# A change to a kernel

A Trainium2 kernel in raw Bass. Each change is traced through the code before it is run; then its result is given, and at the end why.

## The inputs

From the reference program:

~~~python
D_MODEL = 1024
BATCH = 1
SEQ = 256
DEPTH = 2
CTX_LEN = 256
GRID_W = 64
N_MOD = 6
NA_HEADS = 8
NA_HEAD_DIM = 64
NA_WIDTH = NA_HEADS * NA_HEAD_DIM
WIN_R_MAX = 8
WIN_C = 16
QC_BLK = 16
KC_BLK = QC_BLK + WIN_C
DN_HEADS = 4
DN_HEAD_DIM = 128
DN_WIDTH = DN_HEADS * DN_HEAD_DIM
DN_CONV = 5
DN_CHUNK = 64
ROPE_BASE = 10000.0
SC_WIDTH = 512
SC_CONV = 3
N_BRANCH = 3
N_EXPERTS = 16
N_GROUPS = 4
EXPERTS_PER_GROUP = N_EXPERTS // N_GROUPS
TOP_K = 2
D_EXPERT = 512
EPS = 1e-6
NEG_INF = -1e30
P_SIZES = (3 * NA_WIDTH, 3 * DN_WIDTH, DN_WIDTH, 4 * DN_HEADS, 3 * SC_WIDTH, N_BRANCH * D_MODEL)
P_TOTAL = 3 * NA_WIDTH + 3 * DN_WIDTH + DN_WIDTH + 4 * DN_HEADS + 3 * SC_WIDTH + N_BRANCH * D_MODEL
kernel_name = "hybrid_natten_deltanet_shortconv_moe_dit"
_drawn_inputs = setup_inputs
def setup_inputs(seed: int = 0) -> dict:
    key = jax.random.key(seed)
    ks = jax.random.split(key, 32)
    f32 = jnp.float32
    nrm = lambda k, shape, scale: jax.random.normal(k, shape, f32) * scale
    dt = jnp.exp(jax.random.uniform(ks[14], (DEPTH, 2, DN_HEADS), f32, math.log(1e-3), math.log(1e-1)))
    return {
        'x': nrm(ks[0], (BATCH, SEQ, D_MODEL), 1.0),
        'c': nrm(ks[1], (BATCH, D_MODEL), 1.0),
        'ctx': nrm(ks[2], (BATCH, CTX_LEN, D_MODEL), 1.0),
        'c_ctx': nrm(ks[3], (D_MODEL,), 1.0),
        'w_ada': nrm(ks[4], (DEPTH, D_MODEL, N_MOD * D_MODEL), 0.5 * D_MODEL ** -0.5),
        'b_ada': nrm(ks[5], (DEPTH, N_MOD * D_MODEL), 0.02),
        'norm_mix_g': 1.0 + nrm(ks[6], (DEPTH, D_MODEL), 0.02),
        'norm_ffn_g': 1.0 + nrm(ks[7], (DEPTH, D_MODEL), 0.02),
        'w_in': nrm(ks[8], (DEPTH, D_MODEL, P_TOTAL), D_MODEL ** -0.5),
        'na_q_norm_g': 1.0 + nrm(ks[9], (DEPTH, NA_HEAD_DIM), 0.02),
        'na_k_norm_g': 1.0 + nrm(ks[10], (DEPTH, NA_HEAD_DIM), 0.02),
        'na_rpb': nrm(ks[11], (DEPTH, NA_HEADS, 2 * WIN_R_MAX - 1, 2 * WIN_C - 1), 0.1),
        'dn_conv_w': nrm(ks[12], (DEPTH, DN_CONV, 3 * DN_WIDTH), DN_CONV ** -0.5),
        'dn_a_log': jnp.log(jax.random.uniform(ks[13], (DEPTH, 2, DN_HEADS), f32, 1.0, 16.0)),
        'dn_dt_bias': dt + jnp.log(-jnp.expm1(-dt)),
        'dn_out_norm_g': 1.0 + nrm(ks[15], (DEPTH, DN_HEAD_DIM), 0.02),
        'sc_conv_w': nrm(ks[16], (DEPTH, SC_CONV, SC_WIDTH), SC_CONV ** -0.5),
        'w_branch_na': nrm(ks[17], (DEPTH, NA_WIDTH, D_MODEL), NA_WIDTH ** -0.5),
        'w_branch_dn': nrm(ks[18], (DEPTH, DN_WIDTH, D_MODEL), DN_WIDTH ** -0.5),
        'w_branch_sc': nrm(ks[19], (DEPTH, SC_WIDTH, D_MODEL), SC_WIDTH ** -0.5),
        'w_out': nrm(ks[20], (DEPTH, D_MODEL, D_MODEL), D_MODEL ** -0.5),
        'w_router': nrm(ks[21], (D_MODEL, N_EXPERTS), D_MODEL ** -0.5),
        'router_bias': nrm(ks[22], (N_EXPERTS,), 0.01),
        'moe_w_gate': nrm(ks[23], (DEPTH, N_EXPERTS, D_MODEL, D_EXPERT), D_MODEL ** -0.5),
        'moe_w_up': nrm(ks[24], (DEPTH, N_EXPERTS, D_MODEL, D_EXPERT), D_MODEL ** -0.5),
        'moe_w_down': nrm(ks[25], (DEPTH, N_EXPERTS, D_EXPERT, D_MODEL), D_EXPERT ** -0.5),
    }
def setup_inputs(seed=0):
    import zlib
    import numpy as np
    out = dict(_drawn_inputs(seed))
    spreads = {}
    factors = {'na_q_norm_g': 8.0, 'na_k_norm_g': 8.0, 'na_rpb': 32.328, 'dn_out_norm_g': 6.396}
    for name, (base, spread) in spreads.items():
        noise = np.random.default_rng([zlib.crc32(name.encode()), seed]).standard_normal(out[name].shape)
        drawn = base * np.exp(spread * noise) if base else spread * noise
        out[name] = jnp.asarray(drawn.astype(out[name].dtype))
    for name, factor in factors.items():
        out[name] = (out[name] * factor).astype(out[name].dtype)
    return out
~~~

## The kernel

This version passes the check below. Parts that the changes do not touch are left out, as marked.

~~~python
from contextlib import ExitStack
import numpy as np
# ... lines 3 to 8 stand in the diff
AX_X = mybir.AxisListType.X
P = 128
D_MODEL, SEQ, CTX_LEN, DEPTH = 1024, 256, 256, 2
GRID_W = 64
NA_HEADS, NA_D, DN_HEADS, DN_D = 8, 64, 4, 128
WIN_C, WIN_R_MAX = 16, 8
N_EXPERTS, N_GROUPS, D_EXPERT = 16, 4, 512
EPS = 1e-6
NEG_INF = -1e30
TOK = CTX_LEN + SEQ
KT = D_MODEL // P
NTT = TOK // P
RING = 6
CHUNK = 2048
NT = 54
# ... lines 24 to 34 left out
T_OT = 32
T_STATE = 44
# ... lines 37 to 47 stand in the diff
TILES_ADA, TILES_IN, TILES_MERGE, TILES_OUT, TILES_EXP = 24, 40, 48, 8, 4
TILES_LAYER = TILES_ADA + TILES_IN + TILES_MERGE + TILES_OUT + N_EXPERTS * TILES_EXP
# ... lines 50 to 55 stand in the diff
    t = TILES_LAYER * l
    for chunks, tiles, of in ((CHUNKS_ADA, TILES_ADA, lambda m: m), (CHUNKS_IN, TILES_IN, lambda m: 2 * m + 1),
                              (CHUNKS_MERGE, TILES_MERGE, lambda m: 8 * (m // 3) + (3, 5, 7)[m % 3]),
# ... lines 59 to 104 left out
    def __init__(self, sem, names, before=0):
        self.sem, self.names, self.seen = sem, names, 0
# ... lines 107 to 110 left out
    def next(self, name):
        assert self.names[self.seen] == name, (self.names[self.seen], name)
        self.seen += 1
        return self.sem
def build(nc, x, c, ctx, c_ctx, w_ada, b_ada, norm_mix_g, norm_ffn_g, w_in, na_q_norm_g, na_k_norm_g, na_rpb,
# ... lines 116 to 122 left out
    comb_rows = nc.dram_tensor("comb_rows", [DEPTH, N_EXPERTS, TOK], F32).ap()
    with ExitStack() as stack:
        def sb(name, shape, dt=F32):
            return stack.enter_context(nc.sbuf_tensor(name, shape, dt))
        def sem(name):
# ... lines 128 to 135 stand in the diff
        col_a = [sb(f"col_a{l}", [P, RA_N]) for l in range(DEPTH)]
        col_b = [sb(f"col_b{l}", [P, RB_N]) for l in range(DEPTH)]
        wab = [sb(f"wab{l}", [P, KT, 16]) for l in range(DEPTH)]
        alog = [sb(f"alog{l}", [P, 8]) for l in range(DEPTH)]
        dtb = [sb(f"dtb{l}", [P, 8]) for l in range(DEPTH)]
        rpb = T[0:NA_HEADS * 15, T_ROWS + 1, 0:P * DEPTH].rearrange("r (l c) -> r l c", l=DEPTH)
# ... lines 142 to 147 stand in the diff
        gdec = sb("gdec", [P, 2, NTT, 4])
        tmp_g = sb("tmp_g", [P, 3, NTT, 8])
        beta = sb("beta", [P, NTT, 8])
        negG = sb("negG", [P, 2, NTT, 4])
        ea = sb("ea", [P, 8])
# ... lines 153 to 162 stand in the diff
        flag = sb("flag", [P, 1], U32)
        bank = [stack.enter_context(nc.psum_tensor(f"bank{i}", [P, 512], F32)) for i in range(8)]
# ... lines 165 to 170 left out
        s_chunk = [sem(f"s_chunk{i}") for i in range(RING)]
        s_tile = [sem(f"s_tile{b}") for b in range(2)]
        s_taken = [sem(f"s_taken{b}") for b in range(2)]
# ... lines 174 to 179 stand in the diff
            links[name] += 1
            ins.then_inc(chain[name], 1)
            eng.wait_ge(chain[name], links[name])
        def line(name, names):
            return Line(sem(name), names)
        shared = {}
        def on(name, names):
            s_, before = shared[name] if name in shared else (sem(name), 0)
# ... lines 188 to 195 stand in the diff
            return tt >= 2 or l < DEPTH - 1
        CH = [[(j, d, (j if d == 0 else (1, 0, 3, 2)[j])) for j in range(4) for d in range(2)] for _ in range(1)][0]
# ... lines 198 to 210 left out
        for l in range(DEPTH):
            e = {}
            n = f"L{l}"
            t0 = 256 if l == DEPTH - 1 else 0
            e["t0"] = t0
# ... lines 216 to 225 stand in the diff
            e["sq"] = on("sq_act", list(range(20)))
            e["st"] = on("st_pe", list(range(20)))
            e["rt"] = on("rt_act", list(range(20)))
            e["nrm"] = on("nrm_dve", list(range(20)))
# ... lines 230 to 258 left out
            e["ra"] = line(n + "router_act", ["sig"])
            e["rd"] = on("router_dve", ["comb", "rk", "ov", "flag", "slots", "back"])
            e["oh"] = on("onehot_dve", list(range(N_EXPERTS)))
            e["ohp"] = line(n + "onehot_pe", list(range(N_EXPERTS)))
# ... lines 263 to 269 stand in the diff
            e["bt"] = line(n + "back_pe", list(range(2 * NTT)))
            e["bx"] = line(n + "back_x_dve", list(range(2 * NTT)))
            e["f_chunk"] = [sem(n + f"f_chunk{i}") for i in range(RING)]
# ... lines 273 to 278 left out
        def chunk_wait(eng, C0, i, per, s):
            assert per % RING == 0 or isinstance(i, int)
            if isinstance(i, int):
                q = C0 + per * i + s
                eng.wait_ge(s_chunk[q % RING], 16 * (q // RING + 1))
# ... lines 284 to 289 stand in the diff
        def _(sp):
            def load(C_, src, k):
                sp.dma_start(w_view(C_, k), src).then_inc(s_chunk[C_ % RING], 16)
            def room(C_):
                if C_ >= RING:
                    u = last_tile_of(C_ - RING)
                    sp.wait_ge(s_tile[u % 2], u // 2 + 1)
            for l in range(DEPTH):
# ... lines 298 to 302 left out
                with sp.Fori(1, CHUNKS_ADA // RING) as i:
                    for s in range(RING):
                        u = TILES_LAYER * l + s
                        sp.wait_ge(s_tile[u % 2], i * (RING // 2) + (u // 2 + 1 - RING // 2))
# ... lines 307 to 367 left out
        def _(pool):
# ... lines 369 to 388 left out
            pool.wait_ge(setup_dve.sem, setup_dve["rpbzero"])
            for l in range(DEPTH):
                pool.dma_start(rpb[:, l, 48:79], na_rpb[l].rearrange("h r c -> (h r) c")).then_inc(s_rpb, 16)
            pool.wait_ge(setup_dve.sem, setup_dve["rpb"])
# ... lines 393 to 395 left out
            for l in range(DEPTH):
# ... lines 397 to 423 left out
                        pool.wait_ge(dd.sem, dd[(j - 1, "S")])
# ... lines 425 to 453 left out
                for n_, tt in enumerate(range(e["t0"] // P, NTT)):
                    if n_ >= 2:
                        pool.wait_ge(e["bt"].sem, 2 * (n_ - 2) + 2)
                    for i in range(2):
                        t_ = T_GATHER + 4 * (n_ % 2) + 2 * i
# ... lines 459 to 475 left out
        def _(pe):
            mm = nc.tensor.matmul
            def tp(out_, in_):
                k = in_.shape[0]
                return nc.tensor.transpose(out_, in_, C[0:k, CA["ident"]][:, 0:k])
            def tile(U0, per, i, j, pairs):
                u = U0 + j
                b = u % 2
                if isinstance(i, int):
                    pe.wait_ge(s_taken[b], (u + per * i) // 2 + 1)
                else:
                    pe.wait_ge(s_taken[b], i * (per // 2) + (u // 2 + 1))
                n = len(pairs)
                for k, (a_, r_) in enumerate(pairs):
                    w_ = r_.shape[1]
                    last = mm(bank[b][:, TOK - w_:TOK], a_, r_, start=(k == 0), stop=(k == n - 1))
                last.then_inc(s_tile[b], 1)
            pe.wait_ge(s_const, 16)
            pe.wait_ge(s_xin, 16 * NTT)
            for k in range(KT):
                if k >= 6:
                    pe.wait_ge(setup_dve.sem, setup_dve[f"x{k - 6}"])
# ... lines 498 to 500 left out
            pe.wait_ge(s_rows, 16 * 12 * DEPTH)
            for i in range(2 * DEPTH):
                rows_, n = ((rows_a, RA_N), (rows_b, RB_N))[i % 2]
                if i >= 2:
# ... lines 505 to 511 stand in the diff
                q = CHUNKS_LAYER * l
                U = TILES_LAYER * l
# ... lines 514 to 533 stand in the diff
                        pe.wait_ge(e[w + "sq"].sem, e[w + "sq"][k])
                        last = mm(bk[:, :], cm("ones"), T[:, k, :], start=(k == 0), stop=(k == KT - 1))
                    last.then_inc(e[w + "ms"].next("ms"), 1)
                mean_square("n1", bank[3])
                pe.wait_ge(e["bias_ld"], 16 * 16)
                for i in range(6):
                    if i >= 4:
                        pe.wait_ge(e["biasm"].sem, e["biasm"][i - 4])
                    mm(bank[4 + i % 4][:, :], cm("flip"), T[:, T_BIAS + i, :], start=True, stop=True).then_inc(e["biasf"].next(i), 1)
                for k in range(KT):
                    pe.wait_ge(e["n1h"].sem, e["n1h"][k])
                with pe.Fori(0, 2) as i:
                    for s in range(6):
                        chunk_wait(pe, q, i, 6, s)
# ... lines 548 to 552 left out
                pe.wait_ge(s_small, 16 * (3 * DEPTH + 2))
# ... lines 554 to 558 left out
                def stat(n_, src, w_, cols):
                    pe.wait_ge(e["sq"].sem, e["sq"][n_])
                    if n_ >= 2:
                        pe.wait_ge(e["rt"].sem, e["rt"][n_ - 2])
                    mm(bank[4 + n_ % 2][:, cols], cm(w_), T[:, T_SQ + n_ % 2, cols], start=True, stop=True)\
                        .then_inc(e["st"].next(n_), 1)
                for s in range(8):
                    chunk_wait(pe, q, 0, 0, s)
# ... lines 567 to 648 left out
                            pe.wait_ge(dd.sem, dd[(j - 1, "S")])
# ... lines 650 to 734 left out
                pe.wait_ge(e["sc"].sem, 1)
# ... lines 736 to 763 left out
                for n_ in range(t0 // 64, 2 * NTT):
                    tt, hf = divmod(n_, 2)
# ... lines 766 to 776 left out
                for x_ in range(N_EXPERTS):
                    pe.wait_ge(e["oh"].sem, e["oh"][x_])
# ... lines 779 to 781 left out
                    last.then_inc(e["ohp"].next(x_), 1)
                pe.wait_ge(e["rd"].sem, e["rd"]["ov"])
                mm(bank[5][:, 256:257], cm("ones"), mx[:, 0, 0:1], start=True, stop=True).then_inc(e["rp"].next("flag"), 1)
                def rows_turned(i, x_, first):
                    if first:
                        pe.wait_ge(e["xg"][i], 16)
# ... lines 788 to 810 stand in the diff
                    pe.wait_ge(s_taken[1], p_ * 4 + (2 * i + U // 2 + 2))
# ... lines 812 to 824 stand in the diff
                with pe.Fori(0, N_EXPERTS // 2 - 1) as p_:
                    expert(p_, 0, False)
# ... lines 827 to 838 left out
                with pe.If(pe.value_load(flag[0:1, 0:1], min_val=0, max_val=1) > 0):
# ... lines 840 to 843 left out
                    with pe.Fori(0, N_EXPERTS) as x_:
                        for s in range(6):
                            pe.wait_ge(e["f_chunk"][s], x_ * 16 + 16)
                            if s == 4:
                                pe.wait_ge(e["f_hid"], x_ * 4 + 8)
                            for m in range(2 if s < 4 else 4):
                                j = 2 * s + m if s < 4 else 4 * s - 8 + m
                                pe.wait_ge(e["f_taken"][j % 2], x_ * 8 + (j // 2 + 1))
# ... lines 852 to 863 left out
        def _(act):
            sc = nc.scalar
            eps = C[:, CA["eps"]]
            act.wait_ge(setup_dve.sem, setup_dve["rows0"])
# ... lines 868 to 873 stand in the diff
                U = TILES_LAYER * l
                lat, full = slice(t0, TOK), slice(0, TOK)
                def taken(u, ins):
                    ins.then_inc(s_taken[u % 2], 1)
# ... lines 878 to 896 stand in the diff
                with act.Fori(0, 2) as i:
                    for j in range(12):
                        cols = lat if j < 4 else full
                        act.wait_ge(s_tile[j % 2], i * 6 + ((U + j) // 2 + 1))
                        taken(j, sc.activation(T[:, bass.ds(i * 12 + j, 1), cols].rearrange("p a b -> p (a b)"), bank[j % 2][:, cols], ACT.Copy))
                U += 24
                act.wait_ge(s_small, 16 * (3 * DEPTH + 2))
                sc.activation(ea[:], alog[l][:], ACT.Exp).then_inc(e["aba"].next("ea"), 1)
                act.wait_ge(e["abd"].sem, e["abd"]["x"])
                sc.activation(tmp_g[:, 1], tmp_g[:, 1], ACT.Exp).then_inc(e["aba"].next("e"), 1)
                act.wait_ge(e["aba"].sem, e["aba"]["e"])
                sc.activation(tmp_g[:, 1], tmp_g[:, 1], ACT.Ln, bias=1.0).then_inc(e["aba"].next("ln"), 1)
                sc.activation(beta[:], ab[:, :, 1, :], ACT.Sigmoid).then_inc(e["aba"].next("sig"), 1)
                def square(n_, src, cols):
                    if n_ >= 2:
                        act.wait_ge(e["st"].sem, e["st"][n_ - 2])
                    sc.activation(T[:, T_SQ + n_ % 2, cols], src, ACT.Square).then_inc(e["sq"].next(n_), 1)
                def root(n_, cols, n):
# ... lines 915 to 917 left out
                    sc.activation(T[:, T_RT + n_ % 2, cols], bank[4 + n_ % 2][:, cols], ACT.Sqrt, bias=eps, scale=1.0 / n)\
                        .then_inc(e["rt"].next(n_), 1)
                for j in range(16):
                    u = U + j
                    dst = T_U + j if j < 12 else T_Z + j - 12
                    if j == 8:
                        for i in range(12):
                            cols = lat if i < 4 else full
                            act.wait_ge(e["conv"].sem, e["conv"][i])
                            sc.activation(T[:, T_DQ + i, cols], T[:, T_DQ + i, cols], ACT.Silu).then_inc(e["silu"].next(i), 1)
# ... lines 928 to 943 left out
                        act.wait_ge(e["sc"].sem, 1)
                        act.wait_ge(e["biasm"].sem, 6)
                    act.wait_ge(e["tp"].sem, e["tp"][n_])
# ... lines 947 to 950 left out
                for n_ in range(N + 1):
# ... lines 952 to 960 left out
                    if n_ >= 1:
# ... lines 962 to 967 left out
                        sc.activation(T[:, T_PT + m_ % 2, 0:keys], bank[4 + m_ % 2][:, 0:keys], ACT.Copy).then_inc(e["aC"].next(m_), 1)
                for j, d, tt in CH:
# ... lines 970 to 974 left out
                    sc.activation(wt[1], bank[2 + 3 * d][:, :], ACT.Exp).then_inc(da.next((j, "eg")), 1)
                    sc.activation(wt[0], wt[0], ACT.Exp).then_inc(da.next((j, "DT")), 1)
# ... lines 977 to 981 left out
                for n_ in range(TILES_MERGE):
                    u = U + n_
                    r_, m_ = divmod(n_, 8)
                    act.wait_ge(s_tile[u % 2], u // 2 + 1)
                    if r_:
                        act.wait_ge(e["mgd"].sem, e["mgd"][4 * (r_ - 1) + m_ % 4])
                    if m_ < 4:
                        sc.activation(T[:, T_BR + m_, lat], bank[u % 2][:, lat], ACT.Copy).then_inc(s_taken[u % 2], 1)
                    else:
                        sc.activation(T[:, T_SG + m_ - 4, lat], bank[u % 2][:, lat], ACT.Sigmoid).then_inc(s_taken[u % 2], 1)
                U += TILES_MERGE + TILES_OUT
                act.wait_ge(s_taken[0], U // 2 + 1)
                act.wait_ge(s_taken[1], U // 2 + 1)
                squares("n2")
                act.wait_ge(e["rp"].sem, e["rp"]["logits"])
                sc.activation(rs[:, 0, t0 // P:, :], bank[4][:, 0:64].rearrange("p (t n) -> p t n", t=4)[:, t0 // P:, :], ACT.Sigmoid)\
                    .then_inc(e["ra"].next("sig"), 1)
# ... lines 999 to 1017 stand in the diff
                expert(N_EXPERTS // 2 - 1, 0, False)
                expert(N_EXPERTS // 2 - 1, 1, True)
                act.wait_ge(e["rd"].sem, e["rd"]["flag"])
                with act.If(act.value_load(flag[0:1, 0:1], min_val=0, max_val=1) > 0):
                    with act.Fori(0, N_EXPERTS) as x_:
                        for f in range(4):
                            j = (0, 1, 4, 5)[f]
                            act.wait_ge(e["f_tile"][j % 2], x_ * 8 + (j // 2 + 1))
                            act.wait_ge(e["f_hid"], x_ * 4 + (f + 1))
                            sc.activation(T[:, F_MSG + f, lat], bank[j % 2][:, lat], ACT.Silu).then_inc(e["f_taken"][j % 2], 1)
# ... lines 1028 to 1031 left out
        def _(dve):
            ve = nc.vector
            def lk(ins):
                link(dve, "dve", ins)
            ve.memset(zero_row[:], 0.0)
            ve.memset(rpb[:], 0.0).then_inc(setup_dve.next("rpbzero"), 1)
            dve.wait_ge(s_rpb, 16 * DEPTH)
            ve.tensor_scalar(rpb[:], rpb[:], 1.0 / NA_SCALE, None, ALU.mult).then_inc(setup_dve.next("rpb"), 1)
            for k in range(KT):
                dve.wait_ge(setup_pe.sem, setup_pe[f"x{k}"])
                ve.tensor_copy(X[:, k, :], bank[2 + k % 6][:, :]).then_inc(setup_dve.next(f"x{k}"), 1)
            for i in range(2 * DEPTH):
# ... lines 1044 to 1049 stand in the diff
                e = ev[l]
                t0 = e["t0"]
                U = TILES_LAYER * l
# ... lines 1053 to 1066 stand in the diff
                        for n_, (s0, v) in enumerate(segs_):
                            last = ve.tensor_scalar(H[:, k, s0:s0 + 256], H[:, k, s0:s0 + 256], gain[:, k, v:v + 1],
                                                    mod[:, sh_at + k, v:v + 1], ALU.mult, ALU.add)
                        last.then_inc(e[w + "h"].next(k), 1)
                norm("n1", 8, 0, RA_MIX, allsegs)
                for i in range(6):
                    dve.wait_ge(e["biasf"].sem, e["biasf"][i])
                    ve.tensor_tensor(T[:, T_BIAS + i, :].rearrange("p (n c) -> p n c", c=64), bank[4 + i % 4][:, :].rearrange("p (n c) -> p n c", c=64),
                                     C[:, CA["win"]].unsqueeze(1).broadcast_to([P, 8, 64]), ALU.add).then_inc(e["biasm"].next(i), 1)
# ... lines 1076 to 1104 left out
                def normed(n_, i_, cols, g, rope):
                    dve.wait_ge(e["rt"].sem, e["rt"][n_])
                    rt_ = T[:, T_RT + n_ % 2, cols]
                    lk(ve.reciprocal(rt_, rt_))
                    if rope:
                        dve.wait_ge(e["rot"].sem, e["rot"][n_ - 8])
                        dve.wait_ge(e["silu"].sem, e["silu"][11])
                        t_ = T[:, i_, 256:512]
# ... lines 1113 to 1146 left out
                for n_ in range(N + 2):
                    if n_ < N:
                        qt, h = items[n_]
                        keys = CTX_LEN if qt < 2 else TOK
                        b_ = bank[2 + n_ % 2]
                        dve.wait_ge(e["aS"].sem, e["aS"][n_])
                        if qt >= 2:
                            t_ = qt - 2
# ... lines 1155 to 1250 left out
                                ve.tensor_copy(v4(S), bk[1]).then_inc(dd.next((j, "S")), 1)
# ... lines 1252 to 1268 left out
                    dve.wait_ge(e["rt"].sem, e["rt"][n_])
# ... lines 1270 to 1275 left out
                for r_ in range(6):
                    hf, b = divmod(r_, 3)
# ... lines 1278 to 1332 left out
                ve.tensor_copy(pair[:, tr, :, 1], R_(7)).then_inc(e["rd"].next("comb"), 1)
# ... lines 1334 to 1336 left out
                ve.tensor_scalar(R_(3), R_(3), -1.0, None, ALU.add).then_inc(e["rd"].next("rk"), 1)
                dve.wait_ge(e["rd"].sem, e["rd"]["rk"])
                lk(ve.tensor_scalar(R_(4), R_(3), CAPACITY - 0.5, None, ALU.is_ge))
                ve.tensor_reduce(mx[:, 0, 0:1], rs[:, 4, tr, :].rearrange("p t n -> p (t n)"), AX_X, ALU.add).then_inc(e["rd"].next("ov"), 1)
                for x_ in range(N_EXPERTS):
                    if x_ >= 2:
                        dve.wait_ge(e["ohp"].sem, e["ohp"][x_ - 2])
                    oh_ = T[:, T_ONEHOT + x_ % 2, :].rearrange("p (t s) -> p t s", t=NTT)[:, tr]
                    ve.tensor_tensor(oh_, cm("iota").unsqueeze(1).broadcast_to([P, nt, P]), R_(3)[:, :, x_:x_ + 1].broadcast_to([P, nt, P]),
                                     ALU.is_equal).then_inc(e["oh"].next(x_), 1)
# ... lines 1347 to 1354 left out
                lk(ve.scalar_tensor_tensor(out=R_(5), in0=R_(1), scalar=1.0, in1=R_(2), op0=ALU.add, op1=ALU.mult))
                lk(ve.tensor_reduce(mx[:, 0:1, :].rearrange("p a b -> p (a b)")[:, 0:nt], R_(5), AX_X, ALU.max))
                ve.tensor_scalar(tok_slot[:, 0, tr], mx[:, 0, 0:nt], -1.0, float(ZERO_ROW), ALU.add, ALU.min)
                lk(ve.scalar_tensor_tensor(out=R_(5), in0=R_(2), scalar=-8.0 * ZERO_ROW, in1=R_(1), op0=ALU.mult, op1=ALU.add))
# ... lines 1359 to 1378 stand in the diff
                expert(N_EXPERTS // 2 - 1, 0, False)
                expert(N_EXPERTS // 2 - 1, 1, True)
                U += N_EXPERTS * TILES_EXP
                n_tt = NTT - t0 // P
                def both_added(n_):
                    dve.wait_ge(e["bg"][n_ % 2], 32 * (n_ // 2 + 1))
                    for hf in range(2):
                        if n_ >= 2:
                            dve.wait_ge(e["bt"].sem, 2 * (n_ - 2) + hf + 1)
                        t_ = T_GATHER + 4 * (n_ % 2) + hf
                        ve.tensor_tensor(T[:, t_, :], T[:, t_, :], T[:, t_ + 2, :], ALU.add).then_inc(e["bs"].sem, 1)
                both_added(0)
                for n_ in range(n_tt):
# ... lines 1392 to 1395 left out
                    for hf in range(2):
                        dve.wait_ge(e["bt"].sem, 2 * n_ + hf + 1)
# ... lines 1398 to 1453 left out
~~~

## The check

Each version is built for the chip and then run in the instruction-level simulator with its race detector on. The run must end, and the outputs must be finite and agree with the reference within bounds. A version can fail by a data race, a semaphore race, a deadlock, NaN or inf, wrong values, a read of memory that it has not written, or a refusal by the build. The simulator fills memory that was never written with NaN and refuses most reads of bytes that still belong to an earlier tile.

## Change 1, to the kernel above

~~~diff
--- before.py
+++ after.py
@@ -3,6 +3,7 @@
 import concourse.bass as bass
 from concourse import mybir
 F32 = mybir.dt.float32
+F32R = mybir.dt.float32r
 U32 = mybir.dt.uint32
 ALU = mybir.AluOpType
 ACT = mybir.ActivationFunctionType
@@ -37,11 +38,15 @@
 T_WORK = ((4, 5, 6, 7, 8, 9, 10, 11), (20, 21, 22, 23, 50, 51, 52, 53))
 T_MERGED = 12
 T_BR, T_SG = 4, 8
-T_ROWS, T_ROUTE = 10, 36
+T_ROWS = 10
+T_RCMP, T_PAIR, T_RS = 20, 21, 23
 T_MODROW = 24
 T_XROW, T_XT, T_MSG, T_HID, T_HT, T_Y = 0, 4, 8, 10, 12, 14
 T_HROW, T_GATHER = 24, 24
 T_ONEHOT = 18
+T_HI_ADA, N_HI_ADA = 12, 3
+T_HI_EXP, N_HI_EXP = 32, 4
+T_XT_LO, T_HT_LO = 48, 52
 F_HID, F_MSG, F_ACC, F_CB, F_COMBT = 0, 8, 12, 20, 22
 RA_B, RA_MIX, RA_FFN, RA_C, RA_N = 0, 48, 56, 64, 80
 RB_CONV, RB_SC, RB_OUT, RB_QG, RB_KG, RB_N = 0, 60, 72, 73, 74, 75
@@ -50,6 +55,7 @@
 CHUNKS_ADA, CHUNKS_IN, CHUNKS_MERGE, CHUNKS_OUT, CHUNKS_EXP = 24, 20, 18, 4, 6
 CAPACITY = P
 ZERO_ROW = N_EXPERTS * CAPACITY
+SPLIT_LAYER = CHUNKS_ADA + N_EXPERTS * CHUNKS_EXP
 CHUNKS_LAYER = CHUNKS_ADA + CHUNKS_IN + CHUNKS_MERGE + CHUNKS_OUT + N_EXPERTS * CHUNKS_EXP
 def last_tile_of(q):
     l, m = divmod(q, CHUNKS_LAYER)
@@ -128,8 +134,12 @@
             return stack.enter_context(nc.semaphore(name))
         X = sb("X", [P, KT, TOK])
         H = sb("H", [P, KT, TOK])
+        w_at = nc.sbuf_base
         W = sb("W", [P, RING, CHUNK])
+        W_R = nc.alloc_sbuf_tensor_at("W_R", [P, RING, CHUNK], F32R, offset=w_at)
+        t_at = nc.sbuf_base
         T = sb("T", [P, NT, TOK])
+        T_R = nc.alloc_sbuf_tensor_at("T_R", [P, NT, TOK], F32R, offset=t_at)
         C = sb("C", [P, NCONST])
         rows_a = [T[0:RA_N, T_ROWS, P * l:P * l + P] for l in range(DEPTH)]
         rows_b = [T[0:RB_N, T_ROWS, P * (2 + l):P * (3 + l)] for l in range(DEPTH)]
@@ -142,6 +152,7 @@
         wrt = sb("wrt", [P, KT, N_EXPERTS])
         rbias = sb("rbias", [P, N_EXPERTS])
         silu_c = sb("silu_c", [P, KT, 2])
+        silu_r = sb("silu_r", [P, KT, 4], F32R)
         mod = sb("mod", [P, 48, 2])
         gain = sb("gain", [P, KT, 2])
         ab = sb("ab", [P, NTT, 2, 8])
@@ -153,10 +164,10 @@
         zero_row = sb("zero_row", [1, P])
         glast = sb("glast", [P, 2, 4])
         mx = sb("mx", [P, 2, 4])
-        rs = T[:, T_ROUTE, :].rearrange("p (i t n) -> p i t n", i=8, t=NTT)
-        rcmp = T[:, T_ROUTE + 1, 0:256].rearrange("p (t g i j) -> p t g i j", t=NTT, g=N_GROUPS, i=4)
+        rs = T[:, T_RS, :].rearrange("p (i t n) -> p i t n", i=8, t=NTT)
+        rcmp = T[:, T_RCMP, 0:256].rearrange("p (t g i j) -> p t g i j", t=NTT, g=N_GROUPS, i=4)
         combT = T[0:N_EXPERTS, F_COMBT, :]
-        pair = T[:, T_ROUTE + 2, 0:128].rearrange("p (t n w) -> p t n w", t=NTT, n=N_EXPERTS)
+        pair = T[:, T_PAIR, 0:128].rearrange("p (t n w) -> p t n w", t=NTT, n=N_EXPERTS)
         slot_comb = sb("slot_comb", [P, N_EXPERTS])
         slot_tok = sb("slot_tok", [P, N_EXPERTS], U32)
         tok_slot = sb("tok_slot", [P, 2, NTT], U32)
@@ -174,6 +185,7 @@
         s_const, s_xin, s_rows, s_small, s_rpb, s_rpb_out, s_out = (sem(n) for n in (
             "s_const", "s_xin", "s_rows", "s_small", "s_rpb", "s_rpb_out", "s_out"))
         s_turned, s_store = sem("s_turned"), sem("s_store")
+        s_hi, s_lo = sem("s_hi"), sem("s_lo")
         chain = {n: sem(f"s_{n}_chain") for n in ("dve", "act", "pool")}
         links = {n: 0 for n in chain}
         def link(eng, name, ins):
@@ -188,8 +200,8 @@
             shared[name] = s_, before + len(names)
             return Line(s_, names, before)
         setup_pe = line("setup_pe", [f"x{i}" for i in range(8)] + [f"rows{i}" for i in range(2 * DEPTH)])
-        setup_dve = line("setup_dve", ["rpbzero", "rpb"] + [f"x{i}" for i in range(8)] + [f"rows{i}" for i in range(2 * DEPTH)])
-        setup_act = line("setup_act", ["silu_c"])
+        setup_dve = line("setup_dve", ["rpbzero", "rpb"] + [f"x{i}" for i in range(8)] + [f"rows{i}" for i in range(2 * DEPTH)] + ["silu_r"])
+        setup_act = line("setup_act", ["silu_c", "silu_hi"])
         def names_na(l):
             return [(qt, h) for qt in range(2 if l == DEPTH - 1 else 0, NTT) for h in range(NA_HEADS)]
         def need_o(l, tt):
@@ -216,10 +228,10 @@
             e["modr"] = line(n + "modrow_pe", ["mod"])
             e["mod"] = on("mod_dve", ["mod", "gain1", "gain2"])
             for w in ("n1", "n2"):
-                e[w + "sq"] = on(w + "sq_act", list(range(KT)))
-                e[w + "ms"] = line(n + w + "ms_pe", ["ms"])
-                e[w + "rt"] = line(n + w + "rt_act", ["rt"])
-                e[w + "h"] = on(w + "h_dve", list(range(KT)))
+                e[w + "sq"] = on("norm_sq_act", list(range(KT)))
+                e[w + "ms"] = on("norm_ms_pe", ["ms"])
+                e[w + "rt"] = on("norm_rt_act", ["rt"])
+                e[w + "h"] = on("norm_h_dve", list(range(KT)))
             e["ab"] = on("ab_pe", ["ab", "G"])
             e["abd"] = on("ab_dve", ["ab", "x", "beta_g", "negG"])
             e["aba"] = on("ab_act", ["ea", "e", "ln", "sig"])
@@ -263,7 +275,7 @@
             e["xg"] = [sem(n + f"xg{i}") for i in range(2)]
             e["xt"] = sem(n + "xt_pe")
             e["xca"], e["xcd"] = sem(n + "xc_act"), sem(n + "xc_dve")
-            e["ht"], e["hc"] = sem(n + "ht_pe"), sem(n + "hc_act")
+            e["ht"], e["hc"], e["hcd"] = sem(n + "ht_pe"), sem(n + "hc_act"), sem(n + "hc_dve")
             e["yst"] = [sem(n + f"yst{i}") for i in range(2)]
             e["bg"] = [sem(n + f"back{i}") for i in range(2)]
             e["bs"] = line(n + "back_dve", list(range(2 * NTT)))
@@ -284,6 +296,13 @@
             else:
                 q = C0 + s
                 eng.wait_ge(s_chunk[q % RING], i * (16 * per // RING) + 16 * (q // RING + 1))
+        def hi_view(C_, k, t_hi, n_hi):
+            b_ = t_hi + 4 * (C_ % n_hi)
+            return T_R[:, b_:b_ + 4, :].rearrange("p a b -> p (a b)").rearrange("p (k n) -> p k n", k=k)
+        def lo_view(C_, k):
+            return W_R[:, C_ % RING, :].rearrange("p (k n) -> p k n", k=k)
+        def flat(ap):
+            return ap.rearrange("p a b -> p (a b)")
         def w_view(C_, k):
             return W[:, C_ % RING, :].rearrange("p (k n) -> p k n", k=k)
         @block.sync
@@ -505,7 +524,7 @@
                     pe.wait_ge(setup_dve.sem, setup_dve[f"rows{i - 2}"])
                 tp(bank[i % 2][:, 0:n], rows_[i // 2]).then_inc(setup_pe.next(f"rows{i}"), 1)
             pe.wait_ge(setup_dve.sem, setup_dve[f"rows{2 * DEPTH - 1}"])
-            pe.wait_ge(setup_act.sem, 1)
+            pe.wait_ge(setup_dve.sem, setup_dve["silu_r"])
             for l in range(DEPTH):
                 e = ev[l]
                 t0 = e["t0"]
@@ -514,20 +533,23 @@
                 lat, full = slice(t0, TOK), slice(0, TOK)
                 if l:
                     pe.wait_ge(ev[l - 1]["x2"].sem, 1)
+                K = SPLIT_LAYER * l
                 with pe.Fori(0, CHUNKS_ADA // RING) as i:
                     for s in range(RING):
-                        chunk_wait(pe, q, i, RING, s)
+                        pe.wait_ge(s_lo, i * RING + (K + s + 1))
                         b = (U + s) % 2
                         pe.wait_ge(s_taken[b], i * (RING // 2) + ((U + s) // 2 + 1))
                         for k in range(KT):
-                            last = mm(bank[b][0:2, 0:256], silu_c[:, k, :], w_view(q + s, KT)[:, k, :], start=(k == 0), stop=(k == KT - 1))
+                            mm(bank[b][0:4, 0:256], silu_r[:, k, :], hi_view(q + s, KT, T_HI_ADA, N_HI_ADA)[:, k, :], start=(k == 0), stop=False)
+                            last = mm(bank[b][0:4, 0:256], silu_r[:, k, :], lo_view(q + s, KT)[:, k, :], start=False, stop=(k == KT - 1))
                         last.then_inc(s_tile[b], 1)
+                K += CHUNKS_ADA
                 q += CHUNKS_ADA
                 U += TILES_ADA
                 for b in range(2):
                     pe.wait_ge(s_taken[b], U // 2 + 1)
                 for i in range(48):
-                    last = tp(bank[2][:, 2 * i:2 * i + 2], T[0:2, T_MODROW + i // 4, P * (i % 4):P * (i % 4) + P])
+                    last = tp(bank[2][:, 4 * i:4 * i + 4], T[0:4, T_MODROW + i // 4, P * (i % 4):P * (i % 4) + P])
                 last.then_inc(e["modr"].next("mod"), 1)
                 def mean_square(w, bk):
                     for k in range(KT):
@@ -788,23 +810,24 @@
                         pe.wait_ge(e["hrc"].sem, 2 * NTT - t0 // 64)
                     else:
                         pe.wait_ge(e["xg"][i], (x_ - i) * 8 + 16)
-                        pe.wait_ge(e["xca"], x_)
                         pe.wait_ge(e["xcd"], x_)
                     for hf in range(2):
                         for k in range(4):
                             last = tp(bank[2 + hf][:, P * k:P * k + P], T[:, T_XROW + 2 * i + hf, P * k:P * k + P])
                         last.then_inc(e["xt"], 1)
                 def expert(p_, i, tail):
-                    xt = T[:, T_XT + 2 * i:T_XT + 2 * i + 2, :].rearrange("p a (k s) -> p (a k) s", k=4)
-                    pe.wait_ge(e["xca"], p_ * 2 + (i + 1))
+                    xt, xt_lo = (T_R[:, t_ + 2 * i:t_ + 2 * i + 2, :].rearrange("p a (k s) -> p (a k) s", k=4) for t_ in (T_XT, T_XT_LO))
                     pe.wait_ge(e["xcd"], p_ * 2 + (i + 1))
                     for t_ in range(2):
                         pe.wait_ge(s_taken[t_], p_ * 4 + (2 * i + (U + t_) // 2 + 1))
                         for c_ in range(2):
                             C_ = q + 6 * i + 2 * t_ + c_
-                            pe.wait_ge(s_chunk[C_ % RING], p_ * 32 + 16 * (C_ // RING + 1))
+                            pe.wait_ge(s_lo, p_ * 12 + (K + 6 * i + 2 * t_ + c_ + 1))
+                            w_hi, w_lo = hi_view(C_, 4, T_HI_EXP, N_HI_EXP), lo_view(C_, 4)
                             for k in range(4):
-                                last = mm(bank[t_][:, :], xt[:, 4 * c_ + k, :], w_view(C_, 4)[:, k, :], start=(c_ + k == 0), stop=(c_ + k == 4))
+                                mm(bank[t_][:, :], xt[:, 4 * c_ + k, :], w_hi[:, k, :], start=(c_ + k == 0), stop=False)
+                                mm(bank[t_][:, :], xt[:, 4 * c_ + k, :], w_lo[:, k, :], start=False, stop=False)
+                                last = mm(bank[t_][:, :], xt_lo[:, 4 * c_ + k, :], w_hi[:, k, :], start=False, stop=(c_ + k == 4))
                         last.then_inc(s_tile[t_], 1)
                     if not tail:
                         rows_turned(1 - i, p_ * 2 + (i + 1), False)
@@ -812,13 +835,17 @@
                     for k in range(4):
                         last = tp(bank[4 + i][:, P * k:P * k + P], T[:, T_HID + i, P * k:P * k + P])
                     last.then_inc(e["ht"], 1)
-                    pe.wait_ge(e["hc"], p_ * 2 + (i + 1))
+                    pe.wait_ge(e["hcd"], p_ * 2 + (i + 1))
                     for t_ in range(2):
                         C_ = q + 6 * i + 4 + t_
                         pe.wait_ge(s_taken[t_], p_ * 4 + (2 * i + (U + 2 + t_) // 2 + 1))
-                        pe.wait_ge(s_chunk[C_ % RING], p_ * 32 + 16 * (C_ // RING + 1))
+                        pe.wait_ge(s_lo, p_ * 12 + (K + 6 * i + 4 + t_ + 1))
+                        w_hi, w_lo = hi_view(C_, 4, T_HI_EXP, N_HI_EXP), lo_view(C_, 4)
                         for k in range(4):
-                            last = mm(bank[t_][:, :], T[:, T_HT + i, P * k:P * k + P], w_view(C_, 4)[:, k, :], start=(k == 0), stop=(k == 3))
+                            h_hi, h_lo = T_R[:, T_HT + i, P * k:P * k + P], T_R[:, T_HT_LO + i, P * k:P * k + P]
+                            mm(bank[t_][:, :], h_hi, w_hi[:, k, :], start=(k == 0), stop=False)
+                            mm(bank[t_][:, :], h_hi, w_lo[:, k, :], start=False, stop=False)
+                            last = mm(bank[t_][:, :], h_lo, w_hi[:, k, :], start=False, stop=(k == 3))
                         last.then_inc(s_tile[t_], 1)
                 rows_turned(0, 0, True)
                 pe.wait_ge(e["rd"].sem, e["rd"]["flag"])
@@ -868,6 +895,8 @@
             for v in range(2):
                 last = sc.activation(silu_c[:, :, v], col_a[0][:, RA_C + 8 * v:RA_C + 8 * v + 8], ACT.Silu)
             last.then_inc(setup_act.next("silu_c"), 1)
+            act.wait_ge(setup_act.sem, setup_act["silu_c"])
+            sc.activation(silu_r[:, :, 0:2], silu_c[:], ACT.Copy).then_inc(setup_act.next("silu_hi"), 1)
             for l in range(DEPTH):
                 e = ev[l]
                 t0 = e["t0"]
@@ -878,19 +907,28 @@
                 def squares(w):
                     for k in range(KT):
                         sc.activation(T[:, k, :], X[:, k, :], ACT.Square).then_inc(e[w + "sq"].next(k), 1)
-                    act.wait_ge(e[w + "ms"].sem, 1)
+                    act.wait_ge(e[w + "ms"].sem, e[w + "ms"]["ms"])
                     sc.activation(T[:, 8, :], bank[3][:, :], ACT.Sqrt, bias=eps, scale=1.0 / D_MODEL).then_inc(e[w + "rt"].next("rt"), 1)
                 if l == 0:
                     act.wait_ge(setup_dve.sem, setup_dve["x7"])
                 else:
                     act.wait_ge(ev[l - 1]["x2"].sem, 1)
-                with act.Fori(0, CHUNKS_ADA // RING) as i:
+                q = CHUNKS_LAYER * l
+                def high(C_, t_hi, n_hi):
+                    sc.activation(flat(hi_view(C_, 4, t_hi, n_hi)), flat(w_view(C_, 4)), ACT.Copy).then_inc(s_hi, 1)
+                for s in range(RING):
+                    chunk_wait(act, q, 0, 0, s)
+                    if s >= N_HI_ADA:
+                        act.wait_ge(s_tile[(U + s - N_HI_ADA) % 2], (U + s - N_HI_ADA) // 2 + 1)
+                    high(q + s, T_HI_ADA, N_HI_ADA)
+                with act.Fori(1, CHUNKS_ADA // RING) as i:
                     for s in range(RING):
-                        b = (U + s) % 2
-                        act.wait_ge(s_tile[b], i * (RING // 2) + ((U + s) // 2 + 1))
-                        sc.activation(T[0:2, bass.ds(i * (RING // 2) + (T_MODROW + s // 2), 1), 256 * (s % 2):256 * (s % 2) + 256].rearrange("p a b -> p (a b)"),
-                                      bank[b][0:2, 0:256], ACT.Copy).then_inc(s_taken[b], 1)
+                        chunk_wait(act, q, i, RING, s)
+                        u = U + s - N_HI_ADA + RING
+                        act.wait_ge(s_tile[u % 2], i * (RING // 2) + (u // 2 + 1 - RING // 2))
+                        high(q + s, T_HI_ADA, N_HI_ADA)
                 U += TILES_ADA
+                q += CHUNKS_LAYER - N_EXPERTS * CHUNKS_EXP
                 squares("n1")
                 act.wait_ge(e["n1h"].sem, e["n1h"][KT - 1])
                 act.wait_ge(s_rpb_out, 16 * DEPTH)
@@ -999,19 +1037,37 @@
                 for n_ in range(t0 // 64, 2 * NTT):
                     act.wait_ge(e["hr"].sem, n_ + 1 - t0 // 64)
                     sc.activation(T[:, T_HROW + n_, :], bank[6 + n_ % 2][:, :], ACT.Copy).then_inc(e["hrc"].sem, 1)
-                act.wait_ge(e["xt"], 1)
-                sc.activation(T[:, T_XT, :], bank[2][:, :], ACT.Copy).then_inc(e["xca"], 1)
+                for s in range(N_HI_EXP):
+                    act.wait_ge(s_chunk[(q + s) % RING], 16 * ((q + s) // RING + 1))
+                    high(q + s, T_HI_EXP, N_HI_EXP)
+                def rows_hi(i, n_):
+                    for hf in range(2):
+                        act.wait_ge(e["xt"], n_ + hf)
+                        sc.activation(T_R[:, T_XT + 2 * i + hf, :], bank[2 + hf][:, :], ACT.Copy).then_inc(e["xca"], 1)
+                rows_hi(0, 1)
+                def chunk_hi(p_, c_):
+                    C_ = q + c_
+                    act.wait_ge(s_chunk[C_ % RING], p_ * 32 + 16 * (C_ // RING + 1))
+                    high(C_, T_HI_EXP, N_HI_EXP)
                 def expert(p_, i, tail):
                     act.wait_ge(s_tile[0], p_ * 4 + (2 * i + U // 2 + 1))
                     sc.activation(T[:, T_MSG + i, :], bank[0][:, :], ACT.Silu).then_inc(s_taken[0], 1)
+                    chunk_hi(p_, 6 * i + 4)
+                    chunk_hi(p_, 6 * i + 5)
                     if not tail:
-                        act.wait_ge(e["xt"], p_ * 4 + (2 * i + 3))
-                        sc.activation(T[:, T_XT + 2 * (1 - i), :], bank[2][:, :], ACT.Copy).then_inc(e["xca"], 1)
+                        rows_hi(1 - i, p_ * 4 + (2 * i + 3))
                     act.wait_ge(e["ht"], p_ * 2 + (i + 1))
-                    sc.activation(T[:, T_HT + i, :], bank[4 + i][:, :], ACT.Copy).then_inc(e["hc"], 1)
+                    sc.activation(T_R[:, T_HT + i, :], bank[4 + i][:, :], ACT.Copy).then_inc(e["hc"], 1)
+                    if not tail:
+                        chunk_hi(p_, 6 * i + 6)
+                        chunk_hi(p_, 6 * i + 7)
+                        act.wait_ge(s_tile[0], p_ * 4 + (2 * i + U // 2 + 2))
+                        chunk_hi(p_, 6 * i + 8)
                     act.wait_ge(s_tile[1], p_ * 4 + (2 * i + U // 2 + 2))
                     act.wait_ge(e["yst"][i], p_ * 16 + 16)
                     sc.activation(T[:, T_Y + 2 * i + 1, :], bank[1][:, :], ACT.Copy).then_inc(s_taken[1], 1)
+                    if not tail:
+                        chunk_hi(p_, 6 * i + 9)
                 with act.Fori(0, N_EXPERTS // 2 - 1) as p_:
                     expert(p_, 0, False)
                     expert(p_, 1, False)
@@ -1044,6 +1100,8 @@
                 dst = ((col_a, RA_N), (col_b, RB_N))[i % 2]
                 dve.wait_ge(setup_pe.sem, setup_pe[f"rows{i}"])
                 ve.tensor_copy(dst[0][i // 2][:, :], bank[i % 2][:, 0:dst[1]]).then_inc(setup_dve.next(f"rows{i}"), 1)
+            dve.wait_ge(setup_act.sem, setup_act["silu_hi"])
+            ve.tensor_tensor(silu_r[:, :, 2:4], silu_c[:], silu_r[:, :, 0:2], ALU.subtract).then_inc(setup_dve.next("silu_r"), 1)
             for b in range(2):
                 ve.memset(mx[:, b, :], 0.0).then_inc(s_taken[b], 1)
             for l in range(DEPTH):
@@ -1053,14 +1111,40 @@
                 lat, full = slice(t0, TOK), slice(0, TOK)
                 segs = [(s0, v) for s0, v in ((0, 1), (CTX_LEN, 0)) if s0 >= t0]
                 allsegs = [(0, 1), (CTX_LEN, 0)]
+                q, K = CHUNKS_LAYER * l, SPLIT_LAYER * l
+                def low(C_, t_hi, n_hi):
+                    w_ = flat(w_view(C_, 4))
+                    ve.tensor_tensor(flat(lo_view(C_, 4)), w_, flat(hi_view(C_, 4, t_hi, n_hi)), ALU.subtract).then_inc(s_lo, 1)
+                def mod_row(i, s):
+                    b = (U + s) % 2
+                    dve.wait_ge(s_tile[b], i * (RING // 2) + ((U + s) // 2 + 1))
+                    tile_ = T[0:4, T_MODROW + i * (RING // 2) + s // 2, :] if isinstance(i, int) else \
+                        flat(T[0:4, bass.ds(i * (RING // 2) + (T_MODROW + s // 2), 1), :])
+                    ve.tensor_copy(tile_[:, 256 * (s % 2):256 * (s % 2) + 256], bank[b][0:4, 0:256]).then_inc(s_taken[b], 1)
+                dve.wait_ge(s_hi, K + 1)
+                low(q, T_HI_ADA, N_HI_ADA)
+                n_ = CHUNKS_ADA // RING - 1
+                with dve.Fori(0, n_) as i:
+                    for s in range(RING):
+                        dve.wait_ge(s_hi, i * RING + (K + s + 2))
+                        low(q + s + 1, T_HI_ADA, N_HI_ADA)
+                        mod_row(i, s)
+                for s in range(RING):
+                    if s < RING - 1:
+                        dve.wait_ge(s_hi, n_ * RING + K + s + 2)
+                        low(q + s + 1, T_HI_ADA, N_HI_ADA)
+                    mod_row(n_, s)
                 U += TILES_ADA
+                K += CHUNKS_ADA
+                q += CHUNKS_LAYER - N_EXPERTS * CHUNKS_EXP
                 dve.wait_ge(e["modr"].sem, 1)
-                lk(ve.tensor_tensor(mod[:], bank[2][:, 0:96].rearrange("p (n v) -> p n v", v=2),
-                                    col_a[l][:, RA_B:RA_B + 48].unsqueeze(2).broadcast_to([P, 48, 2]), ALU.add))
+                rows4 = bank[2][:, 0:192].rearrange("p (n v) -> p n v", v=4)
+                lk(ve.tensor_tensor(mod[:], rows4[:, :, 0:2], col_a[l][:, RA_B:RA_B + 48].unsqueeze(2).broadcast_to([P, 48, 2]), ALU.add))
+                lk(ve.tensor_tensor(mod[:], rows4[:, :, 2:4], mod[:], ALU.add))
                 def norm(w, sc_at, sh_at, row, segs_):
                     lk(ve.scalar_tensor_tensor(out=gain[:], in0=mod[:, sc_at:sc_at + 8, :], scalar=1.0,
                                                in1=col_a[l][:, row:row + 8].unsqueeze(2).broadcast_to([P, 8, 2]), op0=ALU.add, op1=ALU.mult))
-                    dve.wait_ge(e[w + "rt"].sem, 1)
+                    dve.wait_ge(e[w + "rt"].sem, e[w + "rt"]["rt"])
                     lk(ve.reciprocal(T[:, 9, :], T[:, 8, :]))
                     for k in range(KT):
                         lk(ve.tensor_tensor(H[:, k, :], X[:, k, :], T[:, 9, :], ALU.mult))
@@ -1359,20 +1443,38 @@
                 lk(ve.tensor_reduce(mx[:, 1, 0:nt], R_(5), AX_X, ALU.min))
                 ve.tensor_scalar(tok_slot[:, 1, tr], mx[:, 1, 0:nt], 8.0 * ZERO_ROW, float(ZERO_ROW), ALU.add, ALU.min)\
                     .then_inc(e["rd"].next("back"), 1)
-                dve.wait_ge(e["xt"], 2)
-                ve.tensor_copy(T[:, T_XT + 1, :], bank[3][:, :]).then_inc(e["xcd"], 1)
+                def chunk_lo(p_, c_):
+                    dve.wait_ge(s_hi, p_ * 12 + (K + c_ + 1))
+                    low(q + c_, T_HI_EXP, N_HI_EXP)
+                def rows_lo(i, n_):
+                    for hf in range(2):
+                        dve.wait_ge(e["xca"], n_ + hf)
+                        last = ve.tensor_tensor(T_R[:, T_XT_LO + 2 * i + hf, :], bank[2 + hf][:, :], T_R[:, T_XT + 2 * i + hf, :], ALU.subtract)
+                    last.then_inc(e["xcd"], 1)
+                for s in range(N_HI_EXP):
+                    chunk_lo(0, s)
+                rows_lo(0, 1)
                 def expert(p_, i, tail):
+                    chunk_lo(p_, 6 * i + 4)
+                    chunk_lo(p_, 6 * i + 5)
                     dve.wait_ge(s_taken[0], p_ * 4 + (2 * i + U // 2 + 2))
                     dve.wait_ge(s_tile[1], p_ * 4 + (2 * i + U // 2 + 1))
                     comb = slot_comb[:, 2 * p_ + i:2 * p_ + i + 1] if isinstance(p_, int) else slot_comb[:, bass.ds(p_ * 2 + i, 1)]
                     ve.scalar_tensor_tensor(out=T[:, T_HID + i, :], in0=bank[1][:, :], scalar=comb, in1=T[:, T_MSG + i, :],
                                             op0=ALU.mult, op1=ALU.mult).then_inc(s_taken[1], 1)
                     if not tail:
-                        dve.wait_ge(e["xt"], p_ * 4 + (2 * i + 4))
-                        ve.tensor_copy(T[:, T_XT + 2 * (1 - i) + 1, :], bank[3][:, :]).then_inc(e["xcd"], 1)
+                        rows_lo(1 - i, p_ * 4 + (2 * i + 3))
+                    dve.wait_ge(e["hc"], p_ * 2 + (i + 1))
+                    ve.tensor_tensor(T_R[:, T_HT_LO + i, :], bank[4 + i][:, :], T_R[:, T_HT + i, :], ALU.subtract).then_inc(e["hcd"], 1)
+                    if not tail:
+                        chunk_lo(p_, 6 * i + 6)
+                        chunk_lo(p_, 6 * i + 7)
                     dve.wait_ge(s_tile[0], p_ * 4 + (2 * i + U // 2 + 2))
                     dve.wait_ge(e["yst"][i], p_ * 16 + 16)
                     ve.tensor_copy(T[:, T_Y + 2 * i, :], bank[0][:, :]).then_inc(s_taken[0], 1)
+                    if not tail:
+                        chunk_lo(p_, 6 * i + 8)
+                        chunk_lo(p_, 6 * i + 9)
                 with dve.Fori(0, N_EXPERTS // 2 - 1) as p_:
                     expert(p_, 0, False)
                     expert(p_, 1, False)
~~~

### Trace

1. The diff, hunk by hunk.
 - Constants: F32R added; routing scratch moves from T slots 36-38 to 20, 21 and 23; high parts get T 12-23 (ADA) and 32-47 (experts); XT_LO takes 48-51, HT_LO 52-53; SPLIT_LAYER = 24 + 96 = 120.
 - Allocation: `W_R` and `T_R` alias W and T; `silu_r` is new (128 bytes per partition); semaphores `s_hi`, `s_lo` and `hcd` are new.
 - Lines: `silu_hi` and `silu_r` appended; the n1/n2 norm lines become shared.
 - PE: ADA uses four rows and two matmuls per k; experts use three per k; the modrow transposes take 4 rows.
 - ACT: writes the high parts and loses the modrow copies.
 - DVE: writes the low parts, mod rows, XT_LO and HT_LO.

2. Do the aliases address the intended bytes? `w_at = nc.sbuf_base` is read immediately before W, and `t_at` before T. X, H and W are 16384, 16384 and 49152 bytes per partition, so they introduce no odd alignment between them. The shapes equal the originals at 4 bytes. T_HT_LO + 1 = 53 stays below NT = 54. Growth is 128 bytes.

3. Who writes `silu_r`? ACT writes columns 0:2 after waiting for `silu_c`. DVE waits for `silu_hi`, then writes 2:4. PE waits for `setup_dve["silu_r"]`, the last name on that line, and DVE issues it last. All four columns are written before the first matmul. The result rows are hi0, hi1, lo0, lo1. DVE adds `rows4[:, :, 0:2]` and `rows4[:, :, 2:4]`, with one PSUM input each. Transposes fill 48 × 4 = 192 columns of bank 2. The second addition follows the first through `lk`.

4. ADA slots. `hi_view` takes C_ % 3. A trip advances by six chunks, a multiple of 3 and of RING, so the static view holds for every trip of six. Can ACT overwrite a high part still being read? Chunk 3 waits for tile U+0, the reader of chunk 0. For trip i = 1, s = 0, layer 0: u = 3, threshold 3 + (1 + 1 - 3) = 2 on `s_tile[1]`, which is tile 3. For i = 3, s = 5: u = 8, threshold 9 + 5 - 3 = 11 on `s_tile[0]`, which is tile 20, the reader of chunk 20. Chunk 23 shares its slot. This closes.

5. ADA counts on DVE. `low(q)` waits K + 1. In trip 0, s = 0, chunk 1 waits K + 2; in trip 2, s = 5, chunk 18 waits 12 + K + 7 = K + 19. The tail handles chunks 19 to 23. The total is 1 + 18 + 5 = 24. PE waits `s_lo` at 6i + K + s + 1, matching.
 Can the order deadlock? Low of chunk s+1 precedes mod_row of tile s. High of s+1 needs tile s-2, whose bank needed mod_row s-4. Those are earlier, so no cycle forms.

6. In-place W. DVE reads W[C], reads high, and writes the same addresses, element for element. ACT's read of W[C] precedes `s_hi`; PE's reads precede `s_tile`. The load into that ring place waits in `room` for the same tile. The removed `s_chunk` waits of PE are carried by DMA → ACT → `s_hi` → DVE → `s_lo` → PE.

7. What else lives in T 12-23 during ADA? In layer 0 ACT waits for `x7` and in layer 1 for `x2`, so the setup transposes, Y stores, gathers and routing precede. The bias slots are defined in left-out lines, but IN writes T 0-23 before the bias is consumed by the attention, so a bias there would already collide. DVE's mod rows at T 24-35 follow its own back phase, where it waited on `bt`. `s_taken` passes from ACT's last Y to DVE's mod row through PE tiles, so the increments are ordered.

8. Shared norm lines. `on` keeps the offset, and lines are made n1, n2 per layer, the order of use. The two literal waits on 1 became `e[w + "ms"]["ms"]` and `e[w + "rt"]["rt"]`; the printed sq and h waits already index. Each name has one incrementing engine.

9. Expert high slots: C_ % 4, with 12 chunks a trip, a multiple of 4 and 6. Expert 0: chunks 0-3 are made first. Chunks 4 and 5 overwrite 0 and 1 after `s_tile[0]` of gate. Chunks 6 and 7 overwrite 2 and 3 after `ht`, and PE's `ht` follows `s_taken[1]`, hence the up tile. Chunk 8 waits for `s_tile[0]` at U//2 + 2, the first down tile; chunk 9 follows `s_tile[1]` at U//2 + 2. The total is 4 + 15 × 6 + 2 = 96. DVE uses the same order, so `s_hi` thresholds 12p + K + c + 1 fit, with K = 24 or 144.

10. Expert waiting cycle. DVE begins an expert with lows 4 and 5, which need ACT after gate; gate needs only lows 0 and 1, done before. ACT's `rows_hi(1 - i)` waits `xt` at 3 and 4, which PE signals before its wait for the hidden product. DVE's HID precedes `rows_lo`. ACT's HT copy gives `hc`, DVE gives `hcd`, and PE runs down. ACT's chunks 6 and 7 need loads gated by gate, and 8 and 9 by up, already finished. Down 0 then releases ACT and DVE. Trip 7, i = 1 omits the next expert's work consistently.

11. Banks 2 and 3. Counts: `xca` rises 2 per expert, `xcd` one. DVE reads bank 2 after xca ≥ 1, bank 3 after xca ≥ 2, so ACT and DVE never share a bank at once; the Trainium skill's PSUM page makes even two simultaneous reads an error. `rows_turned` waits `xcd`, which follows both readers. Bank 4 + i has `hc` between ACT and DVE, and PE's later rewrite follows `hcd`. Whether left-out Pool lines wait on `xca` is not visible.

12. Moved routing scratch. rs at 23 is first written after the `s_taken` waits and the logits, so DeltaNet work in 20-23 and merges are done. The expert map is XROW 0-3, XT 4-7, MSG 8-9, HID 10-11, HT 12-13, Y 14-17, one-hot 18-19, rcmp 20, pair 21, rs 23, HROW 24-31, high 32-47, low 48-53: disjoint. The fallback's F_CB covers 20-21, which pair now shares, inside the overflow branch whose copying lines are left out; expert flow ends first.

13. Operands. Every F32R matmul operand is written through an F32R view. Accumulation starts once and stops at c_ + k == 4 (c_ = 1, k = 3). DVE instructions have at most one PSUM input and outputs of 4 bytes. The dropped lo × lo product of the experts is second order. ADA includes it through rows 2:4.

14. Weighing. The riskiest new access is the in-place low part in W with the rotating high slots; it is closed by the waits traced in steps 4 to 6 and 9. The remaining doubt lies in left-out bias, Pool and fallback lines, and in the builder's treatment of the alias. The forecast is a pass.

Verdict before the run: it passes the check (chance of passing: 80 in 100).

### Result

The version passed the check.

## Why change 1 passed

A near version failed with a data race:

~~~text
RaceCondition: Single-core race (core 0)
WRITE(T_R_50) without proper synchronization with prior op READ(T) which is DVE instruction #819, but this WRITE is only synchronized with DVE instructions through #790.
Prior Instruction I-11079 : DVE TensorTensor wait:S[s_dve_chain]>=263 out=[dt.float32@T_set+18816:[[27648, 128], [1, 64]]] in=[dt.float32@T_set+18560:[[27648, 128], [1, 64]], dt.float32@T_set+18432:[[27648, 128], [1, 64]]] op=AluOpType.mult  update:S[s_dve_chain]++1
[cut]
~~~

From that version to this one:

~~~diff
--- before.py
+++ after.py
@@ -39,5 +39,6 @@
 T_MERGED = 12
 T_BR, T_SG = 4, 8
-T_ROWS, T_ROUTE = 10, 36
+T_ROWS = 10
+T_RCMP, T_PAIR, T_RS = 20, 21, 23
 T_MODROW = 24
 T_XROW, T_XT, T_MSG, T_HID, T_HT, T_Y = 0, 4, 8, 10, 12, 14
@@ -164,8 +165,8 @@
         glast = sb("glast", [P, 2, 4])
         mx = sb("mx", [P, 2, 4])
-        rs = T[:, T_ROUTE, :].rearrange("p (i t n) -> p i t n", i=8, t=NTT)
-        rcmp = T[:, T_ROUTE + 1, 0:256].rearrange("p (t g i j) -> p t g i j", t=NTT, g=N_GROUPS, i=4)
+        rs = T[:, T_RS, :].rearrange("p (i t n) -> p i t n", i=8, t=NTT)
+        rcmp = T[:, T_RCMP, 0:256].rearrange("p (t g i j) -> p t g i j", t=NTT, g=N_GROUPS, i=4)
         combT = T[0:N_EXPERTS, F_COMBT, :]
-        pair = T[:, T_ROUTE + 2, 0:128].rearrange("p (t n w) -> p t n w", t=NTT, n=N_EXPERTS)
+        pair = T[:, T_PAIR, 0:128].rearrange("p (t n w) -> p t n w", t=NTT, n=N_EXPERTS)
         slot_comb = sb("slot_comb", [P, N_EXPERTS])
         slot_tok = sb("slot_tok", [P, N_EXPERTS], U32)
~~~

Riskiest place: ACT's first expert high parts, issued early. Before `high(q + s, T_HI_EXP, N_HI_EXP)` ACT waits on `s_chunk` and, earlier, on `e["hr"]`. No printed wait there concerns `rd`, the line DVE advances while routing. So the routing scratch must lie outside T 32-47, which is what `T_RCMP, T_PAIR, T_RS = 20, 21, 23` ensures.

The near version had `T_ROUTE` = 36, so `rs`, `rcmp` and `pair` sat in T 36, 37 and 38. The message's row is 27648 = 54 × 512. Offset 18432 is 36 × 512, 18560 is `rs` index 2 and 18816 is index 6. DVE #819 is therefore a routing product inside T 36, and the write is ordered with DVE only through #790.

The message names the write only as `T_R_50`; of the printed writes through `T_R`, only ACT's expert high copies reach T 36. Layer 0 has q = 66, so chunk 69 (s = 3) takes slot 69 % 4 = 1, T 36-39. In layer 1 it would be chunk 229 (s = 1).

The rule, that a write needs an order with a prior read of the same bytes by another engine, comes from the message. In this version the scratch overlaps neither the expert high slots 32-47, nor one-hot 18-19, nor T 48-53. It does overlap the next layer's `T_HI_ADA` slots, 12-23, but ACT there first waits for `x2`.

On a chip. No chip run of this version is shown, and a pass in the simulator leaves that open.

The trace in hindsight. Step 12 decided it: its map puts rcmp, pair and rs at 20, 21 and 23, apart from "high 32-47". It did not say why separation is needed: ACT's early highs have no printed wait on DVE's routing. Step 14 named the in-place low part in W, with the rotation of the high slots, as riskiest instead.

Step 6 is false in "The load into that ring place waits in `room`": for ADA trips 1 to 3 the printed sync loop waits directly, `sp.wait_ge(s_tile[u % 2], i * (RING // 2) + (u // 2 + 1 - RING // 2))`. The ordering it claims still holds there.

Step 7's bias placement, step 11's Pool remark and step 12's fallback order rest on left-out lines. The pass settles for the simulator that the alias builds and that no race was found on the run's path; whether the overflow branch ran is not shown.

To carry over. When a change gives an engine new early writes into a shared scratch buffer, list every tenant of those slots and check that the writer waits on each tenant's last reader. If it does not, check that the slots are disjoint.
